# A change to a kernel

A Trainium2 kernel in raw Bass. Each change is traced through the code before it is run; then its result is given, and at the end why.

## The inputs

From the reference program:

~~~python
D_MODEL = 1024
BATCH = 1
SEQ = 512
DEPTH = 1
EPS = 1e-6
NEG_INF = -1e30
A_HEADS = 8
A_HEAD_DIM = 64
A_WIDTH = A_HEADS * A_HEAD_DIM
DILATED_PATTERNS = ((128, 1), (512, 4), (2048, 16))
A_BLOCK = 64
REL_BUCKETS = 32
REL_MAX_DISTANCE = 1024
B_HEADS = 8
B_Q_LORA = 256
B_KV_LORA = 128
B_QK_NOPE = 64
B_QK_ROPE = 32
B_V_DIM = 64
B_WIDTH = B_HEADS * B_V_DIM
ROPE_THETA = 10000.0
B_Q_BLOCK = 128
MIX_WIDTH = A_WIDTH + B_WIDTH
IN_PROJ_WIDTH = 3 * A_WIDTH + B_Q_LORA + B_KV_LORA + B_QK_ROPE
N_GROUPS = 4
EXPERTS_PER_GROUP = 8
N_EXPERTS = N_GROUPS * EXPERTS_PER_GROUP
TOP_K_IN_GROUP = 2
EXPERT_FF = 256
MOE_BLOCK = 128
HG_HEADS = 8
HG_DK = 128
HG_DV = D_MODEL // HG_HEADS
HG_DIM_K = HG_HEADS * HG_DK
HG_DIM_V = HG_HEADS * HG_DV
RET_HEADS = 4
RET_DK = 256
RET_DV = 256
RET_DIM_K = RET_HEADS * RET_DK
RET_DIM_V = RET_HEADS * RET_DV
ROPE_BASE = 10000.0
MAX_POS_OFFSET = 4096
CHUNK = 64
N_EXPERTS_2 = N_GROUPS * EXPERTS_PER_GROUP
TOP_K = 2
D_EXPERT = 512
def setup_inputs(seed=0):
    out = dict(first_inputs(seed))
    for name, value in second_inputs(seed + 1).items():
        if name != "x":
            out[name + "_2"] = value
    return out
def setup_inputs(seed=0):
    import zlib
    import numpy as np
    out = dict(_drawn_inputs(seed))
    spreads = {}
    factors = {'b_router_group': 4.236, 'b_router_expert': 5.145, 'b_group_2': 3.414}
    for name, (base, spread) in spreads.items():
        noise = np.random.default_rng([zlib.crc32(name.encode()), seed]).standard_normal(out[name].shape)
        drawn = base * np.exp(spread * noise) if base else spread * noise
        out[name] = __import__('jax').numpy.asarray(drawn.astype(out[name].dtype))
    for name, factor in factors.items():
        out[name] = (out[name] * factor).astype(out[name].dtype)
    return out
~~~

## The kernel

This version passes the check below. Parts that the changes do not touch are left out, as marked.

~~~python
from contextlib import ExitStack
import itertools
import numpy as np
import concourse.bass as bass
from concourse import mybir
F32 = mybir.dt.float32
I32 = mybir.dt.int32
ALU = mybir.AluOpType
ACT = mybir.ActivationFunctionType
AX_X = mybir.AxisListType.X
P = 128
SEQ = 512
NT = SEQ // P
D = 1024
KD = D // P
# ... lines 16 to 22 left out
REL_BUCKETS, REL_MAX = 32, 1024
B_HEADS, Q_LORA, KV_LORA, NOPE, ROPE, V_DIM = 8, 256, 128, 64, 32, 64
C_WIDTH = Q_LORA + KV_LORA + ROPE
PAIRS = A_HEADS // 2
# ... lines 27 to 29 left out
ALPHA = 2.0 ** 0.25
# ... lines 31 to 37 left out
GROUPS, PER_GROUP = 4, 8
EXPERTS = GROUPS * PER_GROUP
LOGITS = GROUPS + EXPERTS
SLOTS = 64
BLOCKS_PER_EXPERT = -(-SEQ // SLOTS)
MOST_SPARE = 2 * SEQ // (SLOTS + 1)
SPARE = MOST_SPARE + MOST_SPARE % 2
FIXED, DOUBLE = 6, (10, 21)
BLOCKS = EXPERTS + 2 + SPARE
ROWS = BLOCKS * SLOTS
PAIRS_MAIN, PAIRS_SPARE = EXPERTS // 2 + 1, SPARE // 2
PAIRS_ALL = PAIRS_MAIN + PAIRS_SPARE
# ... lines 50 to 52 left out
TOEP = SEQ + SEQ - P
class Count:
    def __init__(self, sem):
        self.sem, self.base, self.n = sem, 0, 0
    def up(self, k=1):
        self.n += k
        return self.sem, k
    def now(self):
        return self.sem, self.base + self.n
# ... lines 62 to 69 left out
    half, exact = REL_BUCKETS // 2, REL_BUCKETS // 4
# ... lines 71 to 79 left out
    half = ROPE // 2
# ... lines 81 to 84 left out
    scale = np.float32((NOPE + ROPE) ** -0.5)
# ... lines 86 to 90 left out
    place = np.arange(1, SLOTS + 1)
    row = np.concatenate([EXPERTS - e, GROUPS - np.arange(GROUPS), np.arange(BLOCKS) * SLOTS,
                          np.arange(1, BLOCKS_PER_EXPERT) * SLOTS, np.arange(SPARE), place, place[::-1]]).astype(np.float32)
# ... lines 94 to 97 left out
    row = np.concatenate([EXPERTS - e, GROUPS - g]).astype(np.float32)
# ... lines 99 to 129 left out
def build(nc, A, out):
    ctx = ExitStack()
    with ctx:
        def sb(name, shape, dt=F32):
            return ctx.enter_context(nc.sbuf_tensor(name, shape, dt))
        def sem(name):
            return ctx.enter_context(nc.semaphore(name))
        bank = [ctx.enter_context(nc.psum_tensor(f"bank{b}", [P, 512], F32)) for b in range(8)]
        table_dram = nc.dram_tensor("bias_table_dram", (A_HEADS, 2 * SEQ), F32, kind="Internal").ap()
        ident = sb("ident", [P, P])
        xres = sb("xres", [P, NT, D])
        hT = sb("hT", [P, KD, SEQ])
        gains = sb("gains", [P, 3, KD])
        stat = sb("stat", [P, 64])
        stream = sb("stream", [P, 96 * 256])
# ... lines 145 to 168 left out
        zeros, at = cut(at, SEQ)
# ... lines 170 to 198 left out
        ROUTE = LOGITS + BLOCKS + BLOCKS_PER_EXPERT - 1 + SPARE + 2 * SLOTS
# ... lines 200 to 209 stand in the diff
        oTh, at = cut(0, G_HEADS, SEQ)
# ... lines 211 to 222 left out
        gate, at = cut(at, SEQ)
# ... lines 224 to 234 left out
        decay, _ = cut(at, TOEP)
# ... lines 236 to 264 left out
        ln_eps = sb("ln_eps", [P, 1])
# ... lines 266 to 284 left out
        ln_in, m_sig, m_ready, ln_ready = (
            sem(n) for n in "ln_in m_sig m_ready ln_ready".split())
# ... lines 287 to 289 left out
        bias_in, spread, table_out = sem("bias_in"), sem("spread"), sem("table_out")
        toep_in = [sem("toep_in0"), sem("toep_in1")]
        w_pair_in = [sem("w_pair_in0"), sem("w_pair_in1")]
        latent_in, w_o_in = sem("latent_in"), sem("w_o_in")
        dve_own, act_own, pool_own = Count(sem("dve_own")), Count(sem("act_own")), Count(sem("pool_own"))
# ... lines 295 to 303 left out
        c_done, c_ready, c_root, cn_ready, ct_done, ct_ready = (
            sem(n) for n in ("c_done", "c_ready", "c_root", "cn_ready", "ct_done", "ct_ready"))
        q_roped, up_done, vb_done, vb_ready = (sem(n) for n in ("q_roped", "up_done", "vb_done", "vb_ready"))
        squared, ssq_done, r_ready, branch_ready, tile_root = (
            sem(n) for n in ("squared", "ssq_done", "r_ready", "branch_ready", "tile_root"))
        wo_done, x1_ready, final_out = sem("wo_done"), sem("x1_ready"), sem("final_out")
# ... lines 310 to 597 left out
            def copy_turned(p, i):
                n = p * NT + i
                dve.wait_ge(st_done, 2 * n + 2)
                if n >= 2:
                    dve.wait_ge(av_done, n - 1)
                dve.tensor_copy(PT[:, 1, i % 2, :], bank[3][:, :]).then_inc(pt_ready[1], 1)
# ... lines 604 to 731 left out
            def copy_turned(p, i):
                n = p * NT + i
                act.wait_ge(st_done, 2 * n + 1)
                if n >= 2:
                    act.wait_ge(av_done, n - 1)
                act.activation(PT[:, 0, i % 2, :], bank[2][:, :], ACT.Copy).then_inc(pt_ready[0], 1)
# ... lines 738 to 868 left out
        smalls_at = 19 * 1024 - SMALLS
# ... lines 870 to 875 stand in the diff
                m.w_r = smalls[:, P + ROUTE:P + ROUTE + KD * LOGITS].rearrange("p (k n) -> p k n", k=KD)
# ... lines 877 to 886 left out
                m.h, at = cut(at, ff)
                m.hT, at = cut(at, m.fc, P)
# ... lines 889 to 895 stand in the diff
                m.both, m.start, m.room, m.last, m.top, m.ahead = (
                    m.h[:, a * EXPERTS:b * EXPERTS] for a, b in itertools.pairwise((0, 1, 2, 3, 5, 6, 8)))
# ... lines 898 to 903 left out
                lists = work[:, at:at + 2 * NT * EXPERTS]
# ... lines 905 to 931 left out
                slots = ((in_stream(16384), in_stream(0), in_stream(6144), (stream[:, 12288:16384], flat(m.rows)),
# ... lines 933 to 937 left out
                m.wd = [d.rearrange("p (c n) -> p c n", c=m.fc) for _, d in slots]
                m.second, m.index_f, index_i = (lists[:, a:b] for a, b in itertools.pairwise(
# ... lines 940 to 945 stand in the diff
                (m.xt_done, m.xt_ready, m.gu_done, m.sg_ready, m.h_ready, m.ht_done, m.ht_ready, m.d_done,
                 m.y_ready) = (sem(f"{n}_{layer}") for n in
                               "xt_done xt_ready gu_done sg_ready h_ready ht_done ht_ready d_done y_ready".split())
                m.xg_in = [sem(f"xg_in{i}_{layer}") for i in range(2)]
# ... lines 950 to 956 left out
            def slot(m, place):
                return place % m.n_slots, place // m.n_slots + 1
# ... lines 959 to 965 stand in the diff
        moe2.gain = None
        def route_pe(pe, m):
            pe.wait_ge(picked, 2 * m.past + 1)
# ... lines 969 to 977 left out
        def route_dve(dve, m):
            def step(ins):
                ins.then_inc(*dve_own.up())
                dve.wait_ge(*dve_own.now())
            def over(x, n):
                return x.unsqueeze(2).to_broadcast([P, NT, n])
            def rows(r, n):
# ... lines 985 to 1000 left out
            wide = lambda x: x.unsqueeze(3).to_broadcast([P, NT, GROUPS, PER_GROUP])
# ... lines 1002 to 1060 left out
        def lists_dve(dve, m):
            def step(ins):
                ins.then_inc(*dve_own.up())
                dve.wait_ge(*dve_own.now())
            def wide(x, *n):
                for _ in n[1:]:
                    x = x.unsqueeze(2)
                return x.unsqueeze(2).to_broadcast([P, 2 * NT, *n])
# ... lines 1069 to 1077 left out
            step(dve.tensor_scalar(turn, spot, -2.0, SLOTS - 1.0, ALU.mult, ALU.add))
            step(dve.tensor_tensor(turn, turn, odd, ALU.mult))
# ... lines 1080 to 1088 stand in the diff
                dve.wait_ge(*dve_own.now())
            entry = bank[7][:, 0:BLOCKS]
            dve.wait_ge(*after(numbered, m.past + 1))
            step(dve.tensor_scalar(m.second, entry, -0.5 - SEQ, -float(SEQ), ALU.is_ge, ALU.mult))
            for h in range(2):
                half = slice(h * 64, h * 64 + 64)
# ... lines 1095 to 1100 stand in the diff
                ins.then_inc(*dve_own.up())
                dve.wait_ge(*dve_own.now())
# ... lines 1103 to 1126 left out
            dve.tensor_copy(m.blk_i, m.blk).then_inc(routed, 1)
        def gather_pool(pool, m, i, numbers):
            pool.indirect_dma_start(
                out=m.xg[:, i % 2, :], out_offset=None, in_=m.x_dram,
# ... lines 1131 to 1136 stand in the diff
            dve.wait_ge(*dve_own.now())
            dve.tensor_scalar(m.number, m.number, 2.0 * SEQ, None, ALU.subtract).then_inc(*dve_own.up())
# ... lines 1139 to 1154 left out
        def blocks_needed(eng, m):
            eng.wait_ge(routed, m.past + 1)
            return eng.value_load(m.blk_i[0:1, SPARE:SPARE + 1], min_val=0, max_val=MOST_SPARE)
        def spare(eng, need, body):
            with eng.Fori(0, PAIRS_SPARE // 2) as j:
                for b in range(2):
                    with eng.If(need > j * 4 + 2 * b):
                        body(j * 2 + PAIRS_MAIN + b, j + EXPERTS // 4, b)
        def experts_sp(sp, m, first_of=lambda p: p):
            ahead = 2 if m.layer == 1 else 1
# ... lines 1165 to 1176 left out
            def place(p):
                return lambda: listed_expert(p + SPARE + 1) if p >= FIXED else first_of(p)
            def next_spare(first, free):
                with sp.If(need > first):
                    reload([(n, lambda s=s: listed_expert(first + s), slot) for s, (n, slot) in enumerate(free)])
            def body(i, b):
                freed = {p: LAST_BLOCK[p - m.n_slots] + 1 for p in range(m.n_slots, EXPERTS)
# ... lines 1184 to 1190 stand in the diff
            for j in range(ahead):
                next_spare(2 * j, [(LAST_BLOCK[max(p for p in range(EXPERTS) if p % m.n_slots == slot)] + 1, slot)
                                   for slot, _ in m.spare_slots(PAIRS_MAIN + j, EXPERTS // 4, j)])
            spare(sp, need, further)
        def load_results(sp, m):
            rows = m.y_dram.rearrange("(c i p h) n -> i p c (h n)", c=2, i=NT, h=2)
            sp.wait_ge(y_landed, m.past + 1)
            for i in range(NT):
                sp.dma_start(m.yg[:, i::NT, :], rows[i]).then_inc(result_in[i][0], 16)
        def experts_pool(pool, m):
# ... lines 1201 to 1209 stand in the diff
            pool.wait_ge(x_out, 16 * NT * (m.past + 1))
            pool.wait_ge(*after(first_in, m.past + 1))
# ... lines 1212 to 1216 left out
            pool.wait_ge(routed, m.past + 1)
            need = pool.value_load(m.blk_i[0:1, SPARE:SPARE + 1], min_val=0, max_val=MOST_SPARE)
            for j in range(-3, PAIRS_SPARE):
                if j + 3 < PAIRS_SPARE:
# ... lines 1221 to 1237 stand in the diff
            last.then_inc(m.xt_done, 1)
        def spread_pe(pe, m):
            pe.wait_ge(spread, 2 * m.past + 1)
            if m.layer == 2:
                pe.wait_ge(*after(x_laid, NT))
            for k in range(KD):
                for i in range(NT):
                    last = pe.matmul(bank[6 + k // 4][:, k % 4 * P:(k % 4 + 1) * P], m.x_rows[:, i, k * P:(k + 1) * P],
# ... lines 1246 to 1281 stand in the diff
                return m.slot(BLOCK_PLACE[2 * i + s])
            def hidden_of(i, b, s, place):
# ... lines 1284 to 1302 stand in the diff
                    hidden(1)
                    turn_both_pe(pe, m, i)
                    down(0, every)
                else:
                    if not y_free:
                        list_pe(pe, m)
                    hidden(1)
                    turn_hidden_pe(pe, m, i, 0)
                    if y_free:
                        tokens()
                    down(0, every[:mid])
                    turn_hidden_pe(pe, m, i, 1)
                    down(0, every[mid:])
                down(1, every)
                if not y_free:
                    tokens()
# ... lines 1319 to 1323 left out
            def ending(i, b):
# ... lines 1325 to 1332 left out
                hidden_of(i + 1, 1 - b, 0, weights(i + 1, 0))
# ... lines 1334 to 1365 stand in the diff
                           accum_out=stat[:, i:i + 1]).then_inc(*act_own.up())
            act.wait_ge(*act_own.now())
            act.activation(stat[:, i:i + 1], stat[:, i:i + 1], ACT.Sqrt, scale=1.0 / D, bias=ln_eps[:, 0:1]).then_inc(root_ready, 1)
        def last_norm_dve(dve, m, i):
            t = m.yg[:, i, :]
            dve.wait_ge(*after(summed, i + 1))
            for n in range(2):
                part = xres[:, i, n * 512:(n + 1) * 512]
                dve.scalar_tensor_tensor(part, part, ALPHA, bank[2 * i + n][:, :], ALU.mult, ALU.add,
                                         accum_out=bn[:, i, n, 0:1]).then_inc(half_out[0], 1)
            dve.wait_ge(*after(half_out, 2 * i + 2))
            dve.tensor_scalar(mv[:, i, 0:1], bn[:, i, 0, 0:1], bn[:, i, 1, 0:1], -1.0 / D, ALU.add, ALU.mult).then_inc(mean_ready[0], 1)
            dve.wait_ge(*after(mean_ready, i + 1))
            dve.scalar_tensor_tensor(t, xres[:, i, :], mv[:, i, 0:1], m.rows[:, 0, :], ALU.add, ALU.mult).then_inc(*dve_own.up())
# ... lines 1380 to 1400 stand in the diff
                gate_of(i, 1, True)
# ... lines 1402 to 1410 stand in the diff
                src = bank[first_bank + half][:, :].rearrange("p (k t) -> p k t", k=4)
                dst = m.xgT[:, b, 4 * half:4 * half + 4, :]
                if m.gain is None:
                    last = dve.tensor_copy(dst, src)
                else:
# ... lines 1416 to 1437 stand in the diff
                gated(0, 0, False)
# ... lines 1439 to 1453 left out
            def ending(i, b):
# ... lines 1455 to 1458 left out
                turned(i, 1)
# ... lines 1460 to 1475 stand in the diff
            lists_dve(dve, m)
            order_dve(dve, m)
# ... lines 1478 to 1483 stand in the diff
        def both_keys(b):
# ... lines 1485 to 1492 left out
        def hg_proj(pe, x, c, part, parts, to=6):
# ... lines 1494 to 1507 left out
        def after(part, n):
            return part[0], part[1] + n
# ... lines 1510 to 1692 left out
            def step(ins):
                ins.then_inc(*dve_own.up())
                dve.wait_ge(*dve_own.now())
# ... lines 1696 to 1721 left out
            def step(ins):
                ins.then_inc(*dve_own.up())
                dve.wait_ge(*dve_own.now())
# ... lines 1725 to 1734 left out
        def hg_dve(dve):
# ... lines 1736 to 1849 left out
            head(G_HEADS - 2, True, dve_own)
# ... lines 1851 to 1857 stand in the diff
                dve.wait_ge(*own.now())
            other = hT_part[b] if b else hT_sum[0 if n == 2 else 1]
            dve.tensor_tensor(hT_sum[(0, 2, 1, 3)[n]], hT_part[a], other, ALU.subtract).then_inc(*own.up())
# ... lines 1861 to 1895 left out
        def two_products(pe, w, sums, banks, t, part=hT_part, x_sum=hT_sum):
            one, _, three = (bank[b][:, 0:256] for b in banks)
# ... lines 1898 to 1917 left out
        RET_BANKS = ((4, 5, 6), (7, 5, 6), (4, 5, 6))
# ... lines 1919 to 2238 left out
        def _(sp):
# ... lines 2240 to 2244 left out
            w_heads = w_in[:, :, 0:3 * A_WIDTH].rearrange("p k (c n) -> p k c n", c=3)
# ... lines 2246 to 2251 stand in the diff
                    sp.dma_start(toep[p % 2][:, j, :], row).then_inc(toep_in[p % 2], 16)
# ... lines 2253 to 2275 left out
            for c in range(2):
                sp.dma_start(w_up_q[:, c, :, :], w_qu[:, c, :, :]).then_inc(latent_in, 16)
            sp.dma_start(w_up_k, w_kvu[:, :, 0:NOPE]).then_inc(latent_in, 16)
            sp.wait_ge(proj_done, 3)
# ... lines 2280 to 2285 stand in the diff
            sp.wait_ge(biased, 8 * PAIRS)
            sp.wait_ge(fills_ready, 5)
            sp.dma_start(w_o, A["w_out"].rearrange("(k p) n -> p k n", p=P)).then_inc(w_o_in, 16)
# ... lines 2289 to 2406 left out
            for c, g in enumerate(("ln2_g_2", "ln2_b_2")):
                sp.dma_start(moe2.rows[:, c, :], A[g].partition_broadcast(P).rearrange("p a n -> p (a n)")).then_inc(ln_in, 16)
            experts_sp(sp, moe2, lambda p: first + p)
            load_results(sp, moe2)
            for i in range(NT):
# ... lines 2412 to 2417 stand in the diff
            norm_pe(pe, 0, lambda i: xn[:, i % 2, :], xn_ready(0))
# ... lines 2419 to 2435 left out
        def _(pool):
# ... lines 2437 to 2442 stand in the diff
            act.activation(rsum[:, 0, 0:1], ones[:, 0:1], ACT.Sqrt)
            for i in range(NT):
                act.wait_ge(x_in[i], 16)
                act.activation(junk, xres[:, i, :], ACT.Square, accum_out=stat[:, i:i + 1]).then_inc(*act_own.up())
# ... lines 2447 to 2470 left out
            experts_act(act, moe2)
# ... lines 2472 to 2477 stand in the diff
            dve.memset(zeros[:, :], 0.0).then_inc(fills_ready, 1)
# ... lines 2479 to 2502 left out
            for i in range(NT):
                for n in (2 * i, 2 * i + 1):
                    dve.wait_ge(wo_done, n + 1)
                    half = xres[:, i, (n % 2) * 512:(n % 2 + 1) * 512]
# ... lines 2507 to 2539 left out
            dve.wait_ge(route_in, moe2.route_done)
            route_dve(dve, moe2)
# ... lines 2542 to 2554 stand in the diff
    from concourse import mybir as _mybir
# ... lines 2556 to 2562 left out
    up = arrays.pop("w_q_up").reshape(Q_LORA, B_HEADS, NOPE + ROPE)
# ... lines 2564 to 2574 left out
~~~

## The check

Each version is built for the chip and then run in the instruction-level simulator with its race detector on. The run must end, and the outputs must be finite and agree with the reference within bounds. A version can fail by a data race, a semaphore race, a deadlock, NaN or inf, wrong values, a read of memory that it has not written, or a refusal by the build. The simulator fills memory that was never written with NaN and refuses most reads of bytes that still belong to an earlier tile.

## Change 1, to the kernel above

~~~diff
--- before.py
+++ after.py
@@ -200,10 +200,10 @@
         token = sb("token", [P, 2 * NT], I32)
         g_row = stream[:, 23552:24576]
         x_out = sem("x_out")
-        (r_in, lg_done, exp_out, picked, rank_done, routed, result_in3, y_out20,
-         y_landed, passed, y_out21, mixed) = (sem(n) for n in (
-            "r_in lg_done exp_out picked rank_done routed result_in3 y_out20 y_landed"
-            " passed y_out21 mixed").split())
+        (r_in, lg_done, exp_out, picked, rank_done, routed, late_rows, y_out20,
+         y_landed, passed, y_out21, mixed, late_stored) = (sem(n) for n in (
+            "r_in lg_done exp_out picked rank_done routed late_rows y_out20 y_landed"
+            " passed y_out21 mixed late_stored").split())
         masks = sb("masks", [P, LEVELS, P], mybir.dt.uint8)
         masks_wide = stream[:, 8192:8192 + LEVELS * P].bitcast(I32)
         head_row = sb("head_row", [P, 6, G_HEADS])
@@ -870,6 +870,7 @@
         class Moe:
             def __init__(m, layer, ff, weights, smalls, pool_at):
                 m.layer, m.ff, m.fc = layer, ff, ff // P
+                m.late = layer - 1
                 m.w_gate, m.w_up, m.w_down = (A[w] for w in weights)
                 m.before = smalls[:, 0:P]
                 m.route = smalls[:, P:P + ROUTE]
@@ -889,7 +890,7 @@
                 m.y, at = cut(at, 2, D // 2)
                 m.place = m.y[:, 0, :].rearrange("p (i a s) -> p i a s", i=NT, a=2)
                 m.at_place = m.xg[:, 0, :].rearrange("p (n a s) -> p n a s", n=2 * NT, a=2)
-                m.at_block = m.xg[:, 1, 0:2 * NT * BLOCKS].rearrange("p (n b) -> p n b", n=2 * NT)
+                m.at_block = m.xg[:, 1, 0:2 * NT * (BLOCKS + 2)].rearrange("p (n b) -> p n b", n=2 * NT)
                 m.yg, at = cut(at, 2 * NT, D)
                 m.x_rows = m.yg[:, 0:NT, :] if layer == 1 else work[:, pool_at:pool_at + NT * D].rearrange("p (a n) -> p a n", a=NT)
                 m.x_wide = m.x_rows.rearrange("p a (k q) -> p a q k", k=KD)
@@ -940,6 +941,12 @@
                     (0, BLOCKS, 2 * BLOCKS + PAIRS_ALL, 3 * BLOCKS + 2 * PAIRS_ALL)))
                 m.index_i = index_i.bitcast(I32)
                 m.token_of, m.row_of = m.index_i[:, 0:PAIRS_ALL], m.index_i[:, PAIRS_ALL:]
+                used = 3 * BLOCKS + 2 * PAIRS_ALL
+                m.late_f, late_i, m.late_gate = (lists[:, used + a:used + b] for a, b in ((0, 3), (3, 6), (6, 8)))
+                m.late_i = late_i.bitcast(I32)
+                cuts = (0, D, D + 512, D + 1024, D + 1536, D + 2048, D + 2560, D + 2560 + P, D + 2560 + P + 8)
+                (m.late_x, m.late_y, m.late_sum, m.late_g, m.late_b, m.late_t, m.same_slot, m.late_stat) = (
+                    stream[:, a:b] for a, b in itertools.pairwise(cuts))
                 m.blk_i = m.blk_i.bitcast(I32)
                 m.x_dram = nc.dram_tensor(f"x_rows{layer}", (SEQ, D), F32, kind="Internal").ap()
                 m.y_dram = nc.dram_tensor(f"y_rows{layer}", (4 * SEQ, D // 2), F32, kind="Internal").ap()
@@ -959,7 +966,7 @@
             def spare_slots(m, i, q, b):
                 if m.layer == 1:
                     return tuple((2 - 2 * b + s, q - EXPERTS // 4 + 7 + b) for s in range(2))
-                return (0, i - PAIRS_MAIN + 12), (1, i - PAIRS_MAIN + 12)
+                return (0, i - PAIRS_MAIN + 12), (2, i - PAIRS_MAIN + 11)
         moe1 = Moe(1, 256, ("w_gate", "w_up", "w_down"), stream[:, 22528:22528 + SMALLS], 0)
         moe1.gain = gains[:, 2, :]
         moe2 = Moe(2, 512, ("w1_2", "w3_2", "w2_2"), work[:, smalls_at:smalls_at + SMALLS], 0)
@@ -1080,9 +1087,15 @@
             step(dve.scalar_tensor_tensor(spot, spot, 1.0, turn, ALU.add, ALU.add))
             dve.tensor_tensor(m.at_place, wide(spot, 2, SLOTS), m.r_place[:, 0:1, :].unsqueeze(1).to_broadcast([P, 2 * NT, 2, SLOTS]),
                               ALU.is_equal).then_inc(*dve_own.up())
-            step(dve.tensor_tensor(m.at_block, wide(start, BLOCKS), m.r_start.unsqueeze(1).to_broadcast([P, 2 * NT, BLOCKS]),
+            blocks = m.at_block[:, :, 0:BLOCKS]
+            step(dve.tensor_tensor(blocks, wide(start, BLOCKS), m.r_start.unsqueeze(1).to_broadcast([P, 2 * NT, BLOCKS]),
                                    ALU.is_equal))
-            dve.tensor_tensor(m.at_block, m.at_block, wide(m.number, BLOCKS), ALU.mult).then_inc(spread, 1)
+            if m.late:
+                for c in range(2):
+                    mine = slice(c * NT, c * NT + NT)
+                    for n, gate in enumerate((m.gate[:, c, :], m.gate[:, 1 - c, :])):
+                        step(dve.tensor_tensor(m.at_block[:, mine, BLOCKS + n], m.at_block[:, mine, 2 * PAIRS_MAIN - 1], gate, ALU.mult))
+            dve.tensor_tensor(blocks, blocks, wide(m.number, BLOCKS), ALU.mult).then_inc(spread, 1)
         def index_dve(dve, m):
             def step(ins):
                 ins.then_inc(*dve_own.up())
@@ -1095,6 +1108,17 @@
                 dve.scalar_tensor_tensor(m.index_f[half, 0:PAIRS_ALL], entry[half, h::2], 2.0 * SEQ, m.second[half, h::2],
                                          ALU.add, ALU.add).then_inc(*dve_own.up())
                 step(dve.tensor_scalar(m.index_f[half, PAIRS_ALL:], entry[half, :], 2.0, 4.0 * SEQ + h, ALU.mult, ALU.add))
+            if m.late:
+                token, other, row = (m.late_f[:, n:n + 1] for n in range(3))
+                last = slice(2 * PAIRS_MAIN - 1, 2 * PAIRS_MAIN)
+                step(dve.tensor_copy(m.late_gate, bank[7][:, BLOCKS:BLOCKS + 2]))
+                step(dve.scalar_tensor_tensor(token, entry[:, last], 2.0 * SEQ, m.second[:, last], ALU.add, ALU.add))
+                step(dve.scalar_tensor_tensor(other, m.second[:, last], 2.0, entry[:, last], ALU.mult, ALU.add))
+                for h in range(2):
+                    half = slice(h * 64, h * 64 + 64)
+                    step(dve.tensor_scalar(other[half], other[half], 2.0, 6.0 * SEQ + h, ALU.mult, ALU.add))
+                    step(dve.tensor_scalar(row[half], token[half], 2.0, float(h), ALU.mult, ALU.add))
+                step(dve.tensor_copy(m.late_i, m.late_f))
             dve.tensor_copy(m.index_i, m.index_f).then_inc(first_in[0], 1)
         def order_dve(dve, m):
             def step(ins):
@@ -1131,6 +1155,7 @@
                 in_offset=bass.IndirectOffsetOnAxis(ap=numbers, axis=0),
                 bounds_check=SEQ - 1, oob_is_err=False).then_inc(m.xg_in[i % 2], 16)
         def clear_dve(dve, m):
+            dve.wait_ge(*after(y_clear, 16))
             dve.memset(m.aa[:, NT, :], 0.0)
             dve.memset(m.last[:, :, 0:FIXED], 0.0)
             dve.tensor_copy(m.number, token[:, :]).then_inc(*dve_own.up())
@@ -1184,7 +1209,7 @@
                          if p - m.n_slots in BLOCK_PLACE[2 * i:2 * i + 2]}
                 reload([(n, place(p), m.slot(p)[0]) for p, n in freed.items()])
             def further(i, q, b):
-                next_spare((i - PAIRS_MAIN + ahead) * 2, [(i * 2 + s + 1, slot) for s, (slot, _) in enumerate(m.spare_slots(i, q, b))])
+                next_spare((i - PAIRS_MAIN + ahead) * 2, [(i * 2 + s + 1 - m.late, slot) for s, (slot, _) in enumerate(m.spare_slots(i, q, b))])
             for i in range(PAIRS_MAIN):
                 body(i, i % 2)
             need = blocks_needed(sp, m)
@@ -1201,9 +1226,9 @@
             def gather(i):
                 pool.wait_ge(m.xt_done, i - 1)
                 gather_pool(pool, m, i, m.token_of[:, i:i + 1])
-            def store(i):
-                for s in range(2):
-                    pool.wait_ge(m.y_ready, i * 2 + s + 1)
+            def store(i, late=0, lanes=range(2)):
+                for s in lanes:
+                    pool.wait_ge(m.y_ready, i * 2 + s + 1 - late)
                     pool.indirect_dma_start(
                         out=m.y_dram, out_offset=bass.IndirectOffsetOnAxis(ap=m.row_of[:, 2 * i + s:2 * i + s + 1], axis=0),
                         in_=m.y[:, s, :], in_offset=None, bounds_check=4 * SEQ - 1, oob_is_err=False).then_inc(m.y_out[s], 16)
@@ -1221,17 +1246,27 @@
                     with pool.If(need > 2 * j + 6):
                         gather(PAIRS_MAIN + j + 3)
                 if j < 0:
-                    store(PAIRS_MAIN + j)
+                    store(PAIRS_MAIN + j, 0, range(1 if m.late and j == -1 else 2))
                 else:
                     with pool.If(need > 2 * j):
-                        store(PAIRS_MAIN + j)
+                        store(PAIRS_MAIN + j, m.late)
                         for s in range(2):
-                            pool.wait_ge(m.y_out[s], 16 * (PAIRS_MAIN + j + 1))
+                            pool.wait_ge(m.y_out[s], 16 * (PAIRS_MAIN + j + 1 - s * m.late))
                         pool.sem_inc(passed, 1)
             for s in range(2):
-                pool.wait_ge(m.y_out[s], 16 * PAIRS_MAIN)
+                pool.wait_ge(m.y_out[s], 16 * (PAIRS_MAIN - s * m.late))
                 pool.sem_inc(passed, 1)
             pool.sem_inc(y_landed, 1)
+        def late_pool(pool, m):
+            for to, rows, n, most in ((m.late_x, m.x_dram, 0, SEQ), (m.late_y, m.y_dram, 1, 4 * SEQ)):
+                pool.indirect_dma_start(
+                    out=to, out_offset=None, in_=rows, in_offset=bass.IndirectOffsetOnAxis(ap=m.late_i[:, n:n + 1], axis=0),
+                    bounds_check=most - 1, oob_is_err=False).then_inc(late_in[0], 16)
+            pool.wait_ge(*after(late_out, 1))
+            pool.wait_ge(final_out, 16 * NT)
+            pool.indirect_dma_start(
+                out=out.rearrange("t (h n) -> (t h) n", h=2), out_offset=bass.IndirectOffsetOnAxis(ap=m.late_i[:, 2:3], axis=0),
+                in_=m.late_t, in_offset=None, bounds_check=2 * SEQ - 1, oob_is_err=False).then_inc(late_stored, 16)
         def tokens_pe(pe, m, b):
             for k in range(KD):
                 last = pe.transpose(bank[k // 4][:, k % 4 * P:(k % 4 + 1) * P], m.xg[:, b, k * P:(k + 1) * P], ident[:, :])
@@ -1246,36 +1281,39 @@
                                      m.place[:, i].rearrange("p a s -> p (a s)"), start=i == 0, stop=i == NT - 1)
             last.then_inc(m.xt_done, 1)
         def list_pe(pe, m):
+            wide = BLOCKS + 2 * m.late
             pe.wait_ge(spread, 2 * m.past + 2)
             for n in range(2 * NT):
-                last = pe.matmul(bank[7][:, 0:BLOCKS], m.at_place[:, n].rearrange("p a s -> p (a s)"), m.at_block[:, n, :],
+                last = pe.matmul(bank[7][:, 0:wide], m.at_place[:, n].rearrange("p a s -> p (a s)"), m.at_block[:, n, 0:wide],
                                  start=n == 0, stop=n == 2 * NT - 1)
             last.then_inc(numbered[0], 1)
-        def hidden_pe(pe, m, b, s, slot):
+        def hidden_pe(pe, m, b, s, slot, done=None):
             mine, other = s * 64, 64 - s * 64
             for k in range(KD):
                 tokens = m.xgT[:, b, k, s * SLOTS:(s + 1) * SLOTS]
                 pe.matmul(bank[2 + s][other:other + 64, 0:m.ff], tokens, m.wg[slot][:, k, :], start=k == 0, stop=k == KD - 1)
                 last = pe.matmul(bank[2 + s][mine:mine + 64, 0:m.ff], tokens, m.wu[slot][:, k, :], start=k == 0, stop=k == KD - 1)
-            last.then_inc(m.gu_done, 1)
+            last.then_inc(done or m.gu_done, 1)
         def turn_both_pe(pe, m, i):
-            pe.wait_ge(m.h_ready, i * 2 + 2)
+            pe.wait_ge(m.h_ready, i * 2 + 2 - m.late)
             for c in range(m.fc):
                 last = pe.transpose(bank[6][:, c * P:(c + 1) * P], m.h[:, c::m.fc], ident[:, :])
             last.then_inc(m.ht_done, 2)
         def turn_hidden_pe(pe, m, i, s):
+            pe.wait_ge(m.h_ready, i * 2 + s + 1)
+            turn_lane_pe(pe, m, s, m.ht_done)
+        def turn_lane_pe(pe, m, s, done):
             mine = slice(s * 64, s * 64 + 64)
-            pe.wait_ge(m.h_ready, i * 2 + s + 1)
             for c in range(m.fc):
                 last = pe.transpose(bank[6 + s][:, c * SLOTS:(c + 1) * SLOTS], m.h[mine, c::m.fc], ident[mine, mine])
-            last.then_inc(m.ht_done, 1)
-        def down_pe(pe, m, s, slot, chunks):
+            last.then_inc(done, 1)
+        def down_pe(pe, m, s, slot, chunks, done=None):
             for c in chunks:
                 for half in range(2):
                     last = pe.matmul(bank[4 + s][half * 64:half * 64 + 64, :], m.hT[:, c, s * SLOTS:(s + 1) * SLOTS],
                                      m.wd[slot][:, c, half * 512:(half + 1) * 512], start=c == 0, stop=c == m.fc - 1)
             if c == m.fc - 1:
-                last.then_inc(m.d_done, 1)
+                last.then_inc(done or m.d_done, 1)
         def experts_pe(pe, m):
             every, mid = range(m.fc), m.fc // 2
             def weights(i, s):
@@ -1284,19 +1322,19 @@
                 slot, use = place
                 pe.wait_ge(m.gu_in[slot][0], use * 32 + m.gu_in[slot][1])
                 hidden_pe(pe, m, b, s, slot)
-            def down_of(i, s, place, y_free, chunks=every):
+            def down_of(i, s, place, y_free, chunks=every, late=0):
                 slot, use = place
                 if chunks[0] == 0:
-                    pe.wait_ge(m.ht_ready, i * 2 + s + 1)
+                    pe.wait_ge(m.ht_ready, i * 2 + s + 1 - late)
                     pe.wait_ge(m.down_in[slot][0], use * 16 + m.down_in[slot][1])
                     if y_free:
-                        pe.wait_ge(m.y_ready, i * 2 + s - 1)
+                        pe.wait_ge(m.y_ready, i * 2 + s - 1 - late)
                 down_pe(pe, m, s, slot, chunks)
             def pair(i, b, slots, y_free, tokens, both=False):
                 def hidden(s):
                     hidden_of(i, b, s, slots[s])
                 def down(s, chunks):
-                    down_of(i, s, slots[s], y_free, chunks)
+                    down_of(i, s, slots[s], y_free, chunks, m.late if both else 0)
                 pe.wait_ge(m.xt_ready, i + 1)
                 hidden(0)
                 if both:
@@ -1334,32 +1372,49 @@
                 down_of(i, 1, weights(i, 1), True)
                 turn_hidden_pe(pe, m, i + 1, 0)
                 down_of(i + 1, 0, weights(i + 1, 0), True)
-                hidden_of(i + 1, 1 - b, 1, weights(i + 1, 1))
-                turn_hidden_pe(pe, m, i + 1, 1)
-                down_of(i + 1, 1, weights(i + 1, 1), True)
+                if not m.late:
+                    hidden_of(i + 1, 1 - b, 1, weights(i + 1, 1))
+                    turn_hidden_pe(pe, m, i + 1, 1)
+                    down_of(i + 1, 1, weights(i + 1, 1), True)
+            def last_block(b):
+                slot, use = weights(PAIRS_MAIN - 1, 1)
+                pe.wait_ge(m.gu_in[slot][0], use * 32 + m.gu_in[slot][1])
+                hidden_pe(pe, m, b, 1, slot, last_gu[0])
+                pe.wait_ge(*after(last_h, 1))
+                turn_lane_pe(pe, m, 1, last_ht[0])
+                pe.wait_ge(*after(last_htr, 1))
+                pe.wait_ge(m.down_in[slot][0], use * 16 + m.down_in[slot][1])
+                down_pe(pe, m, 1, slot, every, last_d[0])
             def further(i, q, b):
                 pe.wait_ge(m.xg_in[1 - b], q * 16 + 16)
                 pe.sem_inc(passed, 1)
                 tokens_pe(pe, m, 1 - b)
-                pair(i, 1 - b, m.spare_slots(i, q, b), True, lambda: None, True)
-                if m.layer == 2:
-                    pe.wait_ge(m.y_ready, i * 2 + 2)
+                pair(i, 1 if m.late else 1 - b, m.spare_slots(i, q, b), True, lambda: None, True)
+                if m.late:
+                    pe.wait_ge(m.y_ready, i * 2 + 1)
             spread_pe(pe, m)
             turns(body, ending)
-            if m.layer == 2:
-                pe.wait_ge(m.y_ready, 2 * PAIRS_MAIN)
+            if m.late:
+                pe.wait_ge(m.y_ready, 2 * PAIRS_MAIN - 1)
             spare(pe, blocks_needed(pe, m), further)
+            if m.late:
+                last_block((PAIRS_MAIN - 1) % 2)
         diag_ready, summed, half_out, mean_ready = ((x, G_HEADS) for x in (h_init, h_base, h_av, h_nm))
         def sums_pe(pe, m):
             half = lambda a, n: a[:, n * 512:(n + 1) * 512]
             pe.wait_ge(*after(diag_ready, 1))
             for i in range(NT):
                 pe.wait_ge(*after(result_in[i], 32))
+                if i == 3:
+                    pe.wait_ge(*after(late_root, 1))
                 for n in range(2):
                     for c in range(2):
                         last = pe.matmul(bank[2 * i + n][:, :], m.diag[:, c, i, :], half(m.yg[:, c * NT + i, :], n),
                                          start=c == 0, stop=c == 1)
                 last.then_inc(summed[0], 1)
+                if i < 2:
+                    pe.wait_ge(*after((late_z, late_sq)[i], 1))
+                    pe.matmul(bank[7][:, i:i + 1], m.same_slot, m.late_stat[:, i:i + 1], start=True, stop=True).then_inc(late_pair[0], 1)
         def last_norm_act(act, m, i):
             act.wait_ge(*after(mean_ready, i + 1))
             act.activation(m.xg[:, 1, :], xres[:, i, :], ACT.Square, bias=mv[:, i, 0:1],
@@ -1380,21 +1435,23 @@
             root_tile_dve(dve, 6, i)
             dve.scalar_tensor_tensor(t, t, stat[:, i:i + 1], m.rows[:, 1, :], ALU.mult, ALU.add).then_inc(ln_ready, 1)
         def experts_act(act, m):
-            def gate_of(i, s, y_free):
+            def gate_of(i, s, y_free, late=0):
+                act.wait_ge(m.gu_done, i * 2 + s + 1 - late)
+                if y_free:
+                    act.wait_ge(m.h_ready, i * 2 + s - 1 - late)
+                silu(s, m.sg_ready)
+            def silu(s, done):
                 mine, other = s * 64, 64 - s * 64
-                act.wait_ge(m.gu_done, i * 2 + s + 1)
-                if y_free:
-                    act.wait_ge(m.h_ready, i * 2 + s - 1)
-                act.activation(m.sg[mine:mine + 64, :], bank[2 + s][other:other + 64, 0:m.ff], ACT.Silu).then_inc(m.sg_ready, 1)
-            def result(i, y_free):
-                act.wait_ge(m.d_done, i * 2 + 1)
+                act.activation(m.sg[mine:mine + 64, :], bank[2 + s][other:other + 64, 0:m.ff], ACT.Silu).then_inc(done, 1)
+            def result(i, y_free, late=0):
+                act.wait_ge(m.d_done, i * 2 + 1 - late)
                 if y_free:
                     act.wait_ge(m.y_out[0], i * 16)
                 act.activation(m.y[:, 0, :], bank[4][:, :], ACT.Copy).then_inc(m.y_ready, 1)
-            def pair(i, y_free):
-                gate_of(i, 0, y_free)
-                gate_of(i, 1, y_free)
-                result(i, y_free)
+            def pair(i, y_free, late=0):
+                gate_of(i, 0, y_free, late)
+                gate_of(i, 1, y_free, late)
+                result(i, y_free, late)
             def ending(i, b):
                 gate_of(i, 0, True)
                 result(i, True)
@@ -1402,9 +1459,14 @@
                 gate_of(i + 1, 0, True)
                 act.wait_ge(m.y_ready, i * 2 + 2)
                 result(i + 1, True)
-                gate_of(i + 1, 1, True)
+                if not m.late:
+                    gate_of(i + 1, 1, True)
             turns(lambda i, b: pair(i, i > 0), ending)
-            spare(act, blocks_needed(act, m), lambda i, q, b: pair(i, True))
+            spare(act, blocks_needed(act, m), lambda i, q, b: pair(i, True, m.late))
+            if m.late:
+                act.wait_ge(*after(last_gu, 1))
+                act.wait_ge(m.h_ready, 2 * PAIRS_MAIN - 1)
+                silu(1, last_sg[0])
         def tokens_dve(dve, m, i, b, first_bank=0):
             dve.wait_ge(m.xt_done, i + 1)
             for half in range(2):
@@ -1416,22 +1478,70 @@
                     last = dve.tensor_tensor(dst, src, m.gain[:, 4 * half:4 * half + 4].unsqueeze(2).to_broadcast([P, 4, P]),
                                              ALU.mult)
             last.then_inc(m.xt_ready, 1)
+        def late_rows_dve(dve, m):
+            dve.wait_ge(m.d_done, 2 * PAIRS_MAIN - 1)
+            dve.wait_ge(y_landed, m.past + 1)
+            dve.wait_ge(ln_in, 64)
+            dve.tensor_copy(m.same_slot, ident[:, :]).then_inc(*dve_own.up())
+            dve.wait_ge(*dve_own.now())
+            for h in range(2):
+                half, other = slice(h * 64, h * 64 + 64), slice(64 - h * 64, P - h * 64)
+                dve.tensor_copy(m.same_slot[half, other], ident[half, half])
+                dve.tensor_copy(m.late_g[half, :], m.rows[half, 0, h * 512:(h + 1) * 512])
+                dve.tensor_copy(m.late_b[half, :], m.rows[half, 1, h * 512:(h + 1) * 512]).then_inc(*dve_own.up())
+            for c in range(2):
+                for i in range(NT):
+                    last = dve.tensor_scalar(m.diag[:, c, i, :], ident[:, :], m.gate[:, c, i:i + 1], None, ALU.mult)
+            last.then_inc(diag_ready[0], 1)
+            dve.wait_ge(*after(late_in, 32))
+            dve.tensor_scalar(m.late_sum, m.late_y, m.late_gate[:, 1:2], None, ALU.mult).then_inc(*dve_own.up())
+            dve.wait_ge(*dve_own.now())
+            for h in range(2):
+                half = slice(h * 64, h * 64 + 64)
+                natural = lambda x: x.rearrange("p (q k) -> p q k", k=KD)
+                dve.scalar_tensor_tensor(natural(m.late_sum[half, :]),
+                                         m.late_x[half, :].rearrange("p (k q) -> p q k", k=KD)[:, half, :], ALPHA,
+                                         natural(m.late_sum[half, :]), ALU.mult, ALU.add).then_inc(*dve_own.up())
+        def late_sum_dve(dve, m):
+            dve.wait_ge(*after(last_d, 1))
+            dve.wait_ge(*dve_own.now())
+            dve.scalar_tensor_tensor(m.late_sum, m.late_sum, 1.0, bank[5][:, :], ALU.mult, ALU.add,
+                                     accum_out=m.late_stat[:, 0:1]).then_inc(late_z[0], 1)
+        def late_mean_dve(dve, m):
+            dve.wait_ge(*after(late_pair, 1))
+            dve.tensor_scalar(m.late_stat[:, 2:3], bank[7][:, 0:1], -1.0 / D, None, ALU.mult).then_inc(late_mean[0], 1)
+        def late_norm_dve(dve, m):
+            dve.wait_ge(*after(late_root, 1))
+            dve.wait_ge(*after(late_mean, 1))
+            dve.scalar_tensor_tensor(m.late_t, m.late_sum, m.late_stat[:, 2:3], m.late_g, ALU.add, ALU.mult).then_inc(*dve_own.up())
+            dve.reciprocal(m.late_stat[:, 3:4], m.late_stat[:, 3:4]).then_inc(*dve_own.up())
+            dve.wait_ge(*dve_own.now())
+            dve.scalar_tensor_tensor(m.late_t, m.late_t, m.late_stat[:, 3:4], m.late_b, ALU.mult, ALU.add).then_inc(late_out[0], 1)
+        def late_square_act(act, m):
+            act.wait_ge(*after(late_mean, 1))
+            act.activation(m.xg[:, 1, 0:512], m.late_sum, ACT.Square, bias=m.late_stat[:, 2:3],
+                           accum_out=m.late_stat[:, 1:2]).then_inc(late_sq[0], 1)
+        def late_root_act(act, m):
+            act.wait_ge(*after(late_pair, 2))
+            act.activation(m.late_stat[:, 3:4], bank[7][:, 1:2], ACT.Sqrt, scale=1.0 / D, bias=ln_eps[:, 0:1]).then_inc(late_root[0], 1)
         def experts_dve(dve, m, scale_rows=lambda: None):
-            def gated(i, s, y_free):
+            def gated(i, s, y_free, late=0):
                 mine = slice(s * 64, s * 64 + 64)
-                dve.wait_ge(m.sg_ready, i * 2 + s + 1)
+                dve.wait_ge(m.sg_ready, i * 2 + s + 1 - late)
                 if y_free:
-                    dve.wait_ge(m.ht_done, i * 2 + s - 1)
+                    dve.wait_ge(m.ht_done, i * 2 + s - 1 - late)
                 dve.tensor_tensor(m.h[mine, :], bank[2 + s][mine, 0:m.ff], m.sg[mine, :], ALU.mult).then_inc(m.h_ready, 1)
+            def copy_turned(s, done):
+                dve.tensor_copy(m.hT[:, :, s * SLOTS:(s + 1) * SLOTS],
+                                bank[6 + s][:, 0:m.ff // 2].rearrange("p (c t) -> p c t", c=m.fc)).then_inc(done, 1)
             def turned(i, s):
                 dve.wait_ge(m.ht_done, i * 2 + s + 1)
-                dve.tensor_copy(m.hT[:, :, s * SLOTS:(s + 1) * SLOTS],
-                                bank[6 + s][:, 0:m.ff // 2].rearrange("p (c t) -> p c t", c=m.fc)).then_inc(m.ht_ready, 1)
-            def result(i, y_free):
-                dve.wait_ge(m.d_done, i * 2 + 2)
-                dve.wait_ge(m.y_ready, i * 2 + 1)
+                copy_turned(s, m.ht_ready)
+            def result(i, y_free, late=0):
+                dve.wait_ge(m.d_done, i * 2 + 2 - late)
+                dve.wait_ge(m.y_ready, i * 2 + 1 - late)
                 if y_free:
-                    dve.wait_ge(m.y_out[1], i * 16)
+                    dve.wait_ge(m.y_out[1], i * 16 - 16 * late)
                 dve.tensor_copy(m.y[:, 1, :], bank[5][:, :]).then_inc(m.y_ready, 1)
             def first_pair():
                 index_dve(dve, m)
@@ -1460,16 +1570,24 @@
                 gated(i + 1, 0, True)
                 result(i, True)
                 turned(i + 1, 0)
-                gated(i + 1, 1, True)
-                turned(i + 1, 1)
-                result(i + 1, True)
+                if not m.late:
+                    gated(i + 1, 1, True)
+                    turned(i + 1, 1)
+                    result(i + 1, True)
             def further(i, q, b):
-                tokens_dve(dve, m, i, 1 - b)
-                gated(i, 0, True)
-                gated(i, 1, True)
-                dve.wait_ge(m.ht_done, i * 2 + 2)
+                tokens_dve(dve, m, i, 1 if m.late else 1 - b)
+                gated(i, 0, True, m.late)
+                gated(i, 1, True, m.late)
+                dve.wait_ge(m.ht_done, i * 2 + 2 - m.late)
                 dve.tensor_copy(m.hT, bank[6][:, 0:m.ff].rearrange("p (c t) -> p c t", c=m.fc)).then_inc(m.ht_ready, 2)
-                result(i, True)
+                result(i, True, m.late)
+            def last_block():
+                dve.wait_ge(*after(last_sg, 1))
+                dve.wait_ge(m.ht_done, 2 * PAIRS_MAIN - 2)
+                dve.scalar_tensor_tensor(m.h[64:P, :], bank[3][64:P, 0:m.ff], m.late_gate[64:P, 0:1], m.sg[64:P, :], ALU.mult,
+                                         ALU.mult).then_inc(last_h[0], 1)
+                dve.wait_ge(*after(last_ht, 1))
+                copy_turned(1, last_htr[0])
             if m.layer == 2:
                 dve.wait_ge(x_out, 32 * NT)
             tokens_dve(dve, m, 0, 0, 6)
@@ -1478,6 +1596,10 @@
             scale_rows()
             turns(body, ending)
             spare(dve, blocks_needed(dve, m), further)
+            if m.late:
+                late_rows_dve(dve, m)
+                last_block()
+                late_sum_dve(dve, m)
         def view(start, *dims):
             one = work[:, start:start + 1]
             return bass.AP(one.tensor, one.offset, [list(one.ap[0])] + [list(d) for d in dims])
@@ -1851,7 +1973,11 @@
             head(G_HEADS - 1, False, dve_own)
         part_done, part_copied, part_added, sums_of = (s_done, 64), (exp_done, 64), (biased, 64), (pt_ready_dve, NT * 2 * PAIRS)
         numbered, first_in, x_laid = (table_mm, 1), (table_ready, 2), (c_root, 1)
-        result_in = [(toep_in[0], 16 * PAIRS), (toep_in[1], 16 * PAIRS), (latent_in, 112), (result_in3, 0)]
+        last_gu, last_sg, last_h, last_ht, last_htr, last_d = (
+            (x, NT) for x in (c_ready, cn_ready, ct_done, ct_ready, vb_done, vb_ready))
+        late_z, late_pair, late_mean, late_out = ((x, 2) for x in (ssq_done, squared, r_ready, shared))
+        late_sq, late_root, late_in, y_clear = (up_done, 3 * PAIRS), (q_roped, 2 * PAIRS), (late_rows, 0), (table_out, 16)
+        result_in = [(toep_in[0], 16 * PAIRS), (toep_in[1], 16 * PAIRS), (latent_in, 112), (w_o_in, 32)]
         def hT_sums(dve, n, own):
             a, b = (((0, 1), (0, 0)), ((1, 1), (0, 1)), ((1, 1), None), ((1, 0), None))[n]
             if n >= 2:
@@ -2246,6 +2372,9 @@
             def load_pair(p):
                 for c in range(3):
                     sp.dma_start(w_pair[p % 2][:, :, c, :], w_heads[:, :, c, p * P:(p + 1) * P]).then_inc(w_pair_in[p % 2], 16)
+            def clear_rows():
+                sp.dma_start(moe2.y_dram.rearrange("(a p) n -> p a n", p=P),
+                             zeros.unsqueeze(1).to_broadcast([P, 4 * SEQ // P, SEQ])).then_inc(y_clear[0], 16)
             def load_toep(p):
                 for j in range(2):
                     row = bass.AP(table_dram.tensor, (p * 2 + j) * (2 * SEQ), [[1, P], [1, TOEP]])
@@ -2280,6 +2409,7 @@
             load_pair(2)
             sp.wait_ge(proj_done, 6)
             load_pair(3)
+            clear_rows()
             for p in range(2, PAIRS):
                 sp.wait_ge(biased, 8 * (p - 1))
                 load_toep(p)
@@ -2412,6 +2542,7 @@
                 sp.wait_ge(ln_ready, NT + i + 1)
                 sp.dma_start(out[i * P:(i + 1) * P, :], moe2.yg[:, i, :]).then_inc(final_out, 16)
             sp.wait_ge(final_out, 16 * NT)
+            sp.wait_ge(late_stored, 16)
         @block.tensor
         def _(pe):
             pe.wait_ge(ident_in, 16)
@@ -2437,6 +2568,7 @@
             squares_pool(pool)
             experts_pool(pool, moe1)
             experts_pool(pool, moe2)
+            late_pool(pool, moe2)
         @block.scalar
         def _(act):
             act.wait_ge(fills_ready, 4)
@@ -2472,6 +2604,9 @@
             act.activation(rsum[:, 0, 0:1], ones[:, 0:1], ACT.Sqrt)
             for i in range(NT):
                 last_norm_act(act, moe2, i)
+                if i == 0:
+                    late_square_act(act, moe2)
+                    late_root_act(act, moe2)
         @block.vector
         def _(dve):
             dve.memset(relb[REL_BUCKETS:REL_BUCKETS + 1, :], 1.0).then_inc(fills_ready, 1)
@@ -2542,13 +2677,12 @@
             def scale_rows():
                 dve.memset(ln_eps[:, :], LN_EPS).then_inc(*dve_own.up())
             experts_dve(dve, moe2, scale_rows)
-            for c in range(2):
-                for i in range(NT):
-                    last = dve.tensor_scalar(moe2.diag[:, c, i, :], ident[:, :], moe2.gate[:, c, i:i + 1], None, ALU.mult)
-            last.then_inc(diag_ready[0], 1)
-            dve.wait_ge(ln_in, 64)
             for i in range(NT):
                 last_norm_dve(dve, moe2, i)
+                if i == 0:
+                    late_mean_dve(dve, moe2)
+                if i == 1:
+                    late_norm_dve(dve, moe2)
 def kernel(**inputs):
     import numpy as _np
     import concourse.bacc as _bacc
~~~

### Trace

1. Hunks in order.
- Semaphores: `result_in3` becomes `late_rows`; `late_stored` is new.
- `m.late` is 0 for layer 1 and 1 for layer 2. `at_block` widens from 50 to 52 columns per entry.
- `late_f`, `late_i`, `late_gate` sit in `lists`; eight late tiles sit in `stream[:, 0:3720]`.
- `spare_slots` for layer 2 moves from slots 0,1 to 0,2.
- `lists_dve`/`index_dve`: two gate columns through bank 7, and three late indices.
- `clear_dve` waits on `y_clear`; `further` on SP and `store` subtract `late`; `late_pool` is new.
- PE, ACT and DVE expert code: block 33 leaves the main sequence and runs as `last_block` after the spares.
- `sums_pe` adds two matmuls into bank 7. New late sum, mean and norm code.
- Reused semaphores get bases; `clear_rows` zeroes `y_dram`; SP finally waits on `late_stored`.

2. Sizes. SPARE = 16, BLOCKS = 50, PAIRS_MAIN = 17, PAIRS_ALL = 25. `at_block` takes 8*52 = 416 of 1024 columns. `lists` has 256 columns; `used` = 200 and the late fields end at 208. The cuts are 0, 1024, 1536, 2048, 2560, 3072, 3584, 3712, 3720. Bank 7 gets 52 fp32 columns of 512. All fit.

3. Do the indices mean the right rows? `number` is token + 512c - 1024, so `entry` is that when filled and 0 when empty.
- `second` is -512 for c = 1 or empty. `token` = entry + 1024 + second is the token, or 512 when empty, which `bounds_check` SEQ-1 skips.
- `other` = 2*second + entry, then 2*other + 3072 + h. For c = 0: 2*(t-1024)+3072+h = 2t+1024+h, the second choice's row. For c = 1: 2*(t-1536)+3072+h = 2t+h, the first choice's row. Empty gives 1024+h, in bounds and harmless.
- `row` = 2t+h matches `(t h) n`; empty gives 1024+h, which is above 1023 and skipped.
Each dependent operation is in `step`, and `first_in` rises after the `late_i` copy, so Pool sees finished indices.

4. Gate columns: at_block column 33 is copied times the gate before the final `blocks` multiply turns it into numbers. Column 50 takes gate c, column 51 the other choice's. Every product is in `step`, and `spread` comes last. `list_pe` reads 52 columns only when late. Correct.

5. Counts after the main part, layer 2. Blocks 0 to 32 give gu, h, ht, d and y counts of 33. PE waits `y_ready` 2*17-1 = 33. First spare i = 17:
- ACT waits `gu_done` 34 and 35; result waits `d_done` 34 and `y_out[0]` 272, which is 17 stores.
- DVE waits `sg_ready` 34 and 35, `ht_done` 35; result waits `d_done` 35, `y_ready` 34, `y_out[1]` 256, which is 16 stores.
- PE `turn_both` waits `h_ready` 35; `down_of` waits `ht_ready` 34 and 35, and the step of 2 reaches 35. Pair end waits `y_ready` 35.
- Pool stores wait `y_ready` 34 and 35, then `y_out` 288 and 272.
i = 18 adds 2 to each, and the last, i = 24, likewise. The counts agree.

6. Suspicion: ACT's `h_ready` wait for s = 0 is 34-1-1 = 32, while the previous lane-0 block is block 32, count 33. The same holds for `ht_done` in `gated` and for `y_ready` in `down_of`. Is `sg`, `h` or bank 4 overwritten early? PE passed `y_ready` 33 before issuing the spare's matmuls; that count follows block 32's gate, turn and down. ACT needs `gu_done` 34 from those matmuls and DVE needs `sg_ready` 34. For i = 18 the value 34 is exact. The ordering holds transitively.

7. Weight slots: `slot` is place % n_slots. Old constants 12 for slots 0 and 1 agree with three slots and 32 places: slots 0 and 1 have 11 uses, slot 2 has 10, so the next use of slot 2 is 11, as written. Place 31 is slot 1, use 11, and is left alone. SP's `further` waits d_done 34 for slot 0 and 35 for slot 2 at i = 17, the right blocks.

8. Tokens: pair 16 uses `xgT` half 0. Spares all use half 1 on PE and DVE. A rewrite of half 1 follows `xt_done` of the next pair, which PE raises after the earlier pair's matmuls. Transposes still read `xg[1 - b]`. `last_block(0)` reads intact tokens.

9. `last_block` hazards. Bank 3 and bank 5 were freed by the `y_ready` wait. `sg[64:]` is written after `last_gu`. `h[64:]` follows an `ht_done` that DVE has already met. Bank 7 receives the lane transpose and is read by `copy_turned`. All operands of the multiply into `h[64:]` start at partition 64. The gate is folded into h, so bank 5 holds the gated rows, half 0 on partitions 0-63 and half 1 on 64-127, as `late_y` does.

10. Late tiles in `stream[0:3720]` are written after `y_landed`, when slots 0 and 2 are finished, but while PE may still read slot 1. The layer-2 slot addresses, and `m.diag` and `m.yg` relative to slot 1, are in lines left out. The reserved slot fits an intended separation; the printed lines show no overlap.

11. `late_x` layout: `(k q) -> p q k` with q in half h gives columns 512h + (q - 64h)*8 + k, agreeing with `natural` and with `x_wide`. Skipped rows keep old weight data, finite, and are never stored.

12. Tail deadlock? PE: sums 0, wait `late_z` (DVE, before its norm loop), matmul; sums 1, wait `late_sq`. DVE: norm 0 needs ACT's root 0, then `late_mean` after `late_pair` 1. ACT: norm 0, square, then root after `late_pair` 2. DVE norm 1 waits for ACT norm 1, which follows `late_root`, already released by PE. No cycle.
Bank 7: DVE reads column 0 before `late_mean`, and PE's second matmul follows `late_sq`. ACT's read ends before PE i = 3, which waits `late_root`. The Trainium skill treats access to one bank by two engines as a collision; these are ordered. Bank 5 is reused at i = 2 after `late_z`.

13. Statistics: `same_slot` has ones at p and p±64, so the pair sum is full width; -1/D and the 1/D with `ln_eps` follow. `reciprocal` is waited for before use.

14. DRAM: `clear_rows` fills 128x16x512 words. Stores come after DVE's `y_clear` wait through `spread` and `first_in`. Rows of block 33 read as zero, so the ordinary output is finite; `late_pool` overwrites it after `final_out` 64. `late_y` is read after all stores landed, with the full `late_in` 32.

15. `zeros` read by the DMA: the memset is early on DVE, and the projections that raise `proj_done` depend on later DVE work. Whether `w_o` or other data overlays `zeros` before the clear lands is left out; `clear_dve`'s wait covers its own writes. The bases (`w_o_in` 32, `up_done` 12, `q_roped` 8, the NT and 2 bases) also rest on omitted lines; `ssq_done` 2 and `toep_in` 16*PAIRS look consistent.

16. Weighing: every printed count, index and bank order closes. The riskiest new access is the late tiles over `stream` while slot 1 is still in use; `(2, i - PAIRS_MAIN + 11)` with the `y_landed` wait supports it. Residual doubt lies in the overlays and semaphore bases, where a race would come first. A pass is expected.

Verdict before the run: it passes the check (chance of passing: 72 in 100).

### Result

The version deadlocked.

~~~text
DeadlockException: Deadlock detected!
simulate(): machine quiescent with 19 timeline(s) still parked — deadlock:
  core 0 I-11035: parked on SemWait { wait: SyncWait { sync_type: semaphore, id: 185, ant_name: Some("w_o_in"), wait_mode: sem_ge_imm, wait_value: Some(48), wait_reg: None }, receive_overhead_ns: 7 }
  core 0 I-4761: parked on SemWait { wait: SyncWait { sync_type: semaphore, id: 169, ant_name: Some("fin_ready"), wait_mode: sem_ge_imm, wait_value: Some(3), wait_reg: None }, receive_overhead_ns: 12 }
  core 0 I-8194: parked on SemWait { wait: SyncWait { sync_type: semaphore, id: 100, ant_name: Some("x_out"), wait_mode: sem_ge_imm, wait_value: Some(128), wait_reg: None }, receive_overhead_ns: 8 }
  core 0 I-903: parked on SemWait { wait: SyncWait { sync_type: semaphore, id: 112, ant_name: Some("mixed"), wait_mode: sem_ge_imm, wait_value: Some(4), wait_reg: None }, receive_overhead_ns: 0 }
  core 0 I-9226: parked on SemWait { wait: SyncWait { sync_type: semaphore, id: 112, ant_name: Some("mixed"), wait_mode: sem_ge_imm, wait_value: Some(4), wait_reg: None }, receive_overhead_ns: 8 }
[cut]
~~~

## Trying a fix

The message, cut after five of its 19 parked timelines, has one instruction waiting for `w_o_in` at 48. The change set `result_in[3]` to `(w_o_in, 32)`. `load_results` adds 16 per layer and tile, so 48 is the base plus one layer's rows: the layer-1 reader of tile 3, likely in left-out lines. The printed load of `w_o` adds 16 and the layer-1 rows 16 more, 32 in all. The waits for `mixed` 4 and `x_out` 128 are likely behind that fourth tile. A repair has to give tile 3 a counter whose base holds in both layers. Base 16 would need no later use of `w_o_in` in left-out lines. `late_stored` is wholly printed: it can hold the rows at 16 and 32, then the late store at 48.

~~~diff
--- before.py
+++ after.py
@@ -1978,5 +1978,5 @@
         late_z, late_pair, late_mean, late_out = ((x, 2) for x in (ssq_done, squared, r_ready, shared))
         late_sq, late_root, late_in, y_clear = (up_done, 3 * PAIRS), (q_roped, 2 * PAIRS), (late_rows, 0), (table_out, 16)
-        result_in = [(toep_in[0], 16 * PAIRS), (toep_in[1], 16 * PAIRS), (latent_in, 112), (w_o_in, 32)]
+        result_in = [(toep_in[0], 16 * PAIRS), (toep_in[1], 16 * PAIRS), (latent_in, 112), (late_stored, 0)]
         def hT_sums(dve, n, own):
             a, b = (((0, 1), (0, 0)), ((1, 1), (0, 1)), ((1, 1), None), ((1, 0), None))[n]
@@ -2543,5 +2543,5 @@
                 sp.dma_start(out[i * P:(i + 1) * P, :], moe2.yg[:, i, :]).then_inc(final_out, 16)
             sp.wait_ge(final_out, 16 * NT)
-            sp.wait_ge(late_stored, 16)
+            sp.wait_ge(late_stored, 48)
         @block.tensor
         def _(pe):
~~~

Layer 1 waits for 16 and layer 2 for 32, as with the former `result_in3`. The late store is issued after `final_out` 64, hence after PE's wait for 32, so its increment cannot satisfy that wait early; SP then waits for 48. The new risk is one semaphore raised by both SP and Pool DMAs. Larger doubt lies in parts that the deadlock hid: the other borrowed bases and the overlays in `stream`. Chance of passing: 66 in 100.

The patched version stopped with an error in the simulator.

~~~text
RuntimeError: Attempt to update semaphore #113 late_stored in software dma but it must start at 0 and instead its value is 32
~~~

### A second try, on top of the first

The deadlock is gone, so its cause was right, but the patch fell short. The simulator refuses the late store because `late_stored`, #113, stands at 32. Those 32 are the first patch's own: SP's `load_results` adds 16 for tile 3 in each layer through `result_in[3]`. The store in `late_pool` is issued from Pool, a software DMA, and its semaphore has to start at 0. So one counter cannot serve SP's loads first and, while it stands above 0, Pool's DMA later. A repair can keep the two apart without resting on an unprinted base. `late_rows` is raised only by Pool's two late gathers, to 32. The store can raise it to 48, which SP then awaits, while `late_stored` keeps the tile-3 rows alone.

~~~diff
--- before.py
+++ after.py
@@ -1267,5 +1267,5 @@
             pool.indirect_dma_start(
                 out=out.rearrange("t (h n) -> (t h) n", h=2), out_offset=bass.IndirectOffsetOnAxis(ap=m.late_i[:, 2:3], axis=0),
-                in_=m.late_t, in_offset=None, bounds_check=2 * SEQ - 1, oob_is_err=False).then_inc(late_stored, 16)
+                in_=m.late_t, in_offset=None, bounds_check=2 * SEQ - 1, oob_is_err=False).then_inc(late_rows, 16)
         def tokens_pe(pe, m, b):
             for k in range(KD):
@@ -2543,5 +2543,5 @@
                 sp.dma_start(out[i * P:(i + 1) * P, :], moe2.yg[:, i, :]).then_inc(final_out, 16)
             sp.wait_ge(final_out, 16 * NT)
-            sp.wait_ge(late_stored, 48)
+            sp.wait_ge(late_rows, 48)
         @block.tensor
         def _(pe):
~~~

`late_rows` starts at 0 and only Pool's DMAs raise it, to 32 and then 48. Pool issues the store after `late_out`, which follows DVE's wait for 32, so that wait cannot be met by the store. `late_stored` now counts SP's loads alone, at 16 and 32. The run reached the late store, so no earlier wait hangs; what remains open is the store itself and the comparison of the output values. Chance of passing: 88 in 100.

The patched version passed the check.

The run bears out that tile 3's rows need a counter whose base holds in both layers, and that the counter of Pool's store must stand at 0 when a software DMA first raises it. The first cause's claim that `late_stored` "can hold the rows at 16 and 32, then the late store at 48" is false: the simulator refused that store. The layer-1 reader of tile 3 was a guess at left-out lines. The patch cures the fault and gives up the reuse of `w_o_in` for tile 3's rows, which again have a semaphore of their own; the patched version was not run on a chip.

## Why change 1 failed

The rule is code arithmetic: a wait's base must equal what earlier increments contribute. Before the change `result_in3`, raised only for tile 3's rows, started at 0, so its base of 0 was true.

The first try met a second rule: a semaphore that a software DMA raises must start at 0. The simulator's refusal states it, and the Trainium skill's DMA page asks for a dedicated semaphore at 0 at first use.

A chip would hang on the first fault too: the Trainium skill's hang page lists unsatisfiable semaphore waits as a cause (not run).

The trace in hindsight. Step 15 went wrong. It says the bases, "`w_o_in` 32" among them, "also rest on omitted lines", and let the doubt pass without counting. Yet the printed code gave the number to doubt: `sp.dma_start(w_o, A["w_out"]...)` adds 16, with no second increment of that kind printed.

Step 12 asked about deadlock, but only as a cycle in the tail; it never checked that the waits on `result_in[3]` can be reached. Step 16 ranked a race first among the residual doubts, although a base set too high can starve its wait. Its statement that every printed count closes is also false, since that one load stands against a base of 32. In step 5 the `y_out` waits rise by 16 from one spare to the next, not by 2. The index arithmetic of step 3 and the slots of step 7 hold.

The patched version kept every other new base as written and passed.

To carry over. When a change replaces a fresh semaphore by a reused one with a base, add up every increment that semaphore receives before the new use and compare it with the base. A base above the sum can leave the first later wait unmet; a base below it can let that wait pass too early. Check too which kind of DMA raises it: a software DMA needs a semaphore that starts at 0.
